# Coarser pacing of the interleaved attention and retention tasks in the mixer

A Trainium2 kernel in Tile, reviewed for correctness before it was run.

## The reference

~~~python
import math
import jax, jax.numpy as jnp
from jax import lax
import numpy as np
D_MODEL = 1024
BATCH = 1
SEQ = 512
DEPTH = 2
HEAD_DIM = 64
ATTN_Q_HEADS = D_MODEL // (2 * HEAD_DIM)
ATTN_KV_HEADS = max(1, ATTN_Q_HEADS // 4)
RET_HEADS = D_MODEL // (2 * HEAD_DIM)
ATTN_WIDTH = ATTN_Q_HEADS * HEAD_DIM
KV_WIDTH = ATTN_KV_HEADS * HEAD_DIM
RET_WIDTH = RET_HEADS * HEAD_DIM
MIX_WIDTH = ATTN_WIDTH + RET_WIDTH
IN_SPLITS = (ATTN_WIDTH,
             ATTN_WIDTH + KV_WIDTH,
             ATTN_WIDTH + 2 * KV_WIDTH,
             ATTN_WIDTH + 2 * KV_WIDTH + RET_WIDTH,
             ATTN_WIDTH + 2 * KV_WIDTH + 2 * RET_WIDTH,
             ATTN_WIDTH + 2 * KV_WIDTH + 3 * RET_WIDTH)
IN_WIDTH = ATTN_WIDTH + 2 * KV_WIDTH + 4 * RET_WIDTH
WINDOW = 128
ATTN_BLOCK = 128
RET_CHUNK = 128
ROPE_THETA = 10000.0
RET_THETA = 10000.0
D_FF = ((8 * D_MODEL // 3 + 127) // 128) * 128
LN_EPS = 1e-5
GN_EPS = 1e-6
DEEPNORM_ALPHA = (2 * DEPTH) ** 0.25
DEEPNORM_BETA = (8 * DEPTH) ** -0.25
kernel_name = "hybrid_swa_sink_retention_macaron_deepnorm"
def layer_norm(x, g, b):
    xf = x.astype(jnp.float32)
    mu = jnp.mean(xf, axis=-1, keepdims=True)
    var = jnp.mean(jnp.square(xf - mu), axis=-1, keepdims=True)
    return ((xf - mu) * lax.rsqrt(var + LN_EPS)).astype(x.dtype) * g + b
def swiglu_ffn(x, w_gu, w_down):
    a, u = jnp.split(x @ w_gu, 2, axis=-1)
    return (jax.nn.silu(a) * u) @ w_down
def rope_tables(seq):
    pos = jnp.arange(seq, dtype=jnp.float32)
    inv_freq = ROPE_THETA ** (-jnp.arange(0, HEAD_DIM, 2, dtype=jnp.float32) / HEAD_DIM)
    ang = pos[:, None] * inv_freq[None, :]
    return jnp.cos(ang), jnp.sin(ang)
def retention_rotation_tables(seq):
    pos = jnp.arange(seq, dtype=jnp.float32)
    ang_freq = 1.0 / (RET_THETA ** jnp.linspace(0.0, 1.0, HEAD_DIM // 2, dtype=jnp.float32))
    ang = pos[:, None] * ang_freq[None, :]
    return jnp.cos(ang), jnp.sin(ang)
def apply_rope(x, cos, sin):
    c = cos[:, None, :].astype(x.dtype)
    s = sin[:, None, :].astype(x.dtype)
    x1, x2 = jnp.split(x, 2, axis=-1)
    return jnp.concatenate([x1 * c - x2 * s, x2 * c + x1 * s], axis=-1)
def apply_pair_rotation(x, cos, sin):
    c = cos[:, None, :].astype(x.dtype)
    s = sin[:, None, :].astype(x.dtype)
    xe = x[..., 0::2]
    xo = x[..., 1::2]
    return jnp.stack([xe * c - xo * s, xo * c + xe * s], axis=-1).reshape(x.shape)
def sliding_window_sink_attention(q, k, v, sinks):
    B, S, Hq, D = q.shape
    Hkv = k.shape[2]
    G = Hq // Hkv
    C = ATTN_BLOCK
    N = S // C
    qb = (q * (HEAD_DIM ** -0.5)).reshape(B, N, C, Hkv, G, D)
    def with_prev_block(t):
        tb = t.reshape(B, N, C, Hkv, D)
        prev = jnp.pad(tb, ((0, 0), (1, 0), (0, 0), (0, 0), (0, 0)))[:, :-1]
        return jnp.concatenate([prev, tb], axis=2)
    kk = with_prev_block(k)
    vv = with_prev_block(v)
    s = jnp.einsum('bnqhgd,bnkhd->bnhgqk', qb, kk).astype(jnp.float32)
    q_idx = jnp.arange(C)[:, None]
    k_rel = jnp.arange(2 * C)[None, :] - C
    rel = q_idx - k_rel
    band = (rel >= 0) & (rel < WINDOW)
    valid = (jnp.arange(N)[:, None] * C + k_rel) >= 0
    mask = band[None, :, :] & valid[:, None, :]
    s = jnp.where(mask[None, :, None, None, :, :], s, -jnp.inf)
    sink = sinks.astype(jnp.float32).reshape(Hkv, G)[None, None, :, :, None, None]
    m = jnp.maximum(jnp.max(s, axis=-1, keepdims=True), sink)
    p = jnp.exp(s - m)
    denom = jnp.sum(p, axis=-1, keepdims=True) + jnp.exp(sink - m)
    o = jnp.einsum('bnhgqk,bnkhd->bnqhgd', (p / denom).astype(v.dtype), vv)
    return o.reshape(B, S, Hq * D)
def multiscale_retention(q, k, v, gate):
    B, S, H, D = q.shape
    C = RET_CHUNK
    N = S // C
    log_gamma = jnp.log1p(-jnp.exp2(-5.0 - jnp.arange(H, dtype=jnp.float32)))
    idx = jnp.arange(C, dtype=jnp.float32)
    diff = idx[:, None] - idx[None, :]
    decay = jnp.where(diff[None] >= 0,
                      jnp.exp(jnp.maximum(diff, 0.0)[None] * log_gamma[:, None, None]), 0.0)
    w_k = jnp.exp((C - 1.0 - idx)[None, :] * log_gamma[:, None])
    w_q = jnp.exp((idx + 1.0)[None, :] * log_gamma[:, None])
    g_chunk = jnp.exp(C * log_gamma)
    qc = q.reshape(B, N, C, H, D)
    kc = k.reshape(B, N, C, H, D)
    vc = v.reshape(B, N, C, H, D)
    scores = jnp.einsum('bnihd,bnjhd->bnhij', qc, kc) * decay
    intra = jnp.einsum('bnhij,bnjhe->bnihe', scores, vc)
    kv = jnp.einsum('bnjhd,hj,bnjhe->bnhde', kc, w_k, vc)
    def step(state, kv_n):
        return state * g_chunk[None, :, None, None] + kv_n, state
    init = jnp.zeros((B, H, D, D), dtype=kv.dtype)
    _, states = lax.scan(step, init, jnp.moveaxis(kv, 1, 0))
    states = jnp.moveaxis(states, 0, 1)
    cross = jnp.einsum('bnihd,hi,bnhde->bnihe', qc, w_q, states)
    o = (intra + cross).reshape(B, S, H, D).astype(jnp.float32)
    mu = jnp.mean(o, axis=-1, keepdims=True)
    var = jnp.mean(jnp.square(o - mu), axis=-1, keepdims=True)
    o = ((o - mu) * lax.rsqrt(var + GN_EPS)).reshape(B, S, H * D).astype(gate.dtype)
    return jax.nn.silu(gate) * o
def hybrid_mixer(x, w_in, w_out, sinks, rope_cos, rope_sin, ret_cos, ret_sin):
    B, S, _ = x.shape
    h = x @ w_in
    qa, ka, va, qr, kr, vr, gr = jnp.split(h, IN_SPLITS, axis=-1)
    qa = apply_rope(qa.reshape(B, S, ATTN_Q_HEADS, HEAD_DIM), rope_cos, rope_sin)
    ka = apply_rope(ka.reshape(B, S, ATTN_KV_HEADS, HEAD_DIM), rope_cos, rope_sin)
    va = va.reshape(B, S, ATTN_KV_HEADS, HEAD_DIM)
    y_attn = sliding_window_sink_attention(qa, ka, va, sinks)
    qr = apply_pair_rotation(qr.reshape(B, S, RET_HEADS, HEAD_DIM), ret_cos, ret_sin)
    kr = apply_pair_rotation(kr.reshape(B, S, RET_HEADS, HEAD_DIM), ret_cos, ret_sin) * (HEAD_DIM ** -0.5)
    y_ret = multiscale_retention(qr, kr, vr.reshape(B, S, RET_HEADS, HEAD_DIM), gr)
    return jnp.concatenate([y_attn, y_ret], axis=-1) @ w_out
def setup_inputs(seed: int = 0) -> dict:
    key = jax.random.key(seed)
    ks = jax.random.split(key, 16)
    f32 = jnp.float32
    x = jax.random.normal(ks[0], (BATCH, SEQ, D_MODEL), f32)
    col_scale = jnp.concatenate([
        jnp.ones((ATTN_WIDTH + KV_WIDTH,), f32),
        jnp.full((KV_WIDTH,), DEEPNORM_BETA, f32),
        jnp.ones((2 * RET_WIDTH,), f32),
        jnp.full((RET_WIDTH,), DEEPNORM_BETA, f32),
        jnp.ones((RET_WIDTH,), f32)])
    w_in = jax.random.normal(ks[1], (DEPTH, D_MODEL, IN_WIDTH), f32) * (D_MODEL ** -0.5) * col_scale
    w_out = jax.random.normal(ks[2], (DEPTH, MIX_WIDTH, D_MODEL), f32) * (MIX_WIDTH ** -0.5) * DEEPNORM_BETA
    attn_sinks = 0.5 * jax.random.normal(ks[3], (DEPTH, ATTN_Q_HEADS), f32)
    ffn1_w_gu = jax.random.normal(ks[4], (DEPTH, D_MODEL, 2 * D_FF), f32) * (D_MODEL ** -0.5) * DEEPNORM_BETA
    ffn1_w_down = jax.random.normal(ks[5], (DEPTH, D_FF, D_MODEL), f32) * (D_FF ** -0.5) * DEEPNORM_BETA
    ffn2_w_gu = jax.random.normal(ks[6], (DEPTH, D_MODEL, 2 * D_FF), f32) * (D_MODEL ** -0.5) * DEEPNORM_BETA
    ffn2_w_down = jax.random.normal(ks[7], (DEPTH, D_FF, D_MODEL), f32) * (D_FF ** -0.5) * DEEPNORM_BETA
    ln1_g = 1.0 + 0.02 * jax.random.normal(ks[8], (DEPTH, D_MODEL), f32)
    ln1_b = 0.02 * jax.random.normal(ks[9], (DEPTH, D_MODEL), f32)
    ln2_g = 1.0 + 0.02 * jax.random.normal(ks[10], (DEPTH, D_MODEL), f32)
    ln2_b = 0.02 * jax.random.normal(ks[11], (DEPTH, D_MODEL), f32)
    ln3_g = 1.0 + 0.02 * jax.random.normal(ks[12], (DEPTH, D_MODEL), f32)
    ln3_b = 0.02 * jax.random.normal(ks[13], (DEPTH, D_MODEL), f32)
    return {"x": x, "w_in": w_in, "w_out": w_out, "attn_sinks": attn_sinks,
            "ffn1_w_gu": ffn1_w_gu, "ffn1_w_down": ffn1_w_down,
            "ffn2_w_gu": ffn2_w_gu, "ffn2_w_down": ffn2_w_down,
            "ln1_g": ln1_g, "ln1_b": ln1_b, "ln2_g": ln2_g, "ln2_b": ln2_b,
            "ln3_g": ln3_g, "ln3_b": ln3_b}
def reference(x, w_in, w_out, attn_sinks, ffn1_w_gu, ffn1_w_down, ffn2_w_gu, ffn2_w_down,
              ln1_g, ln1_b, ln2_g, ln2_b, ln3_g, ln3_b):
    S = x.shape[1]
    rope_cos, rope_sin = rope_tables(S)
    ret_cos, ret_sin = retention_rotation_tables(S)
    for l in range(DEPTH):
        x = layer_norm(DEEPNORM_ALPHA * x + 0.5 * swiglu_ffn(x, ffn1_w_gu[l], ffn1_w_down[l]),
                       ln1_g[l], ln1_b[l])
        x = layer_norm(DEEPNORM_ALPHA * x + hybrid_mixer(x, w_in[l], w_out[l], attn_sinks[l],
                                                         rope_cos, rope_sin, ret_cos, ret_sin),
                       ln2_g[l], ln2_b[l])
        x = layer_norm(DEEPNORM_ALPHA * x + 0.5 * swiglu_ffn(x, ffn2_w_gu[l], ffn2_w_down[l]),
                       ln3_g[l], ln3_b[l])
    return x
_drawn_inputs = setup_inputs
def setup_inputs(seed=0):
    import zlib
    import numpy as np
    out = dict(_drawn_inputs(seed))
    spreads = {}
    factors = {}
    for name, (base, spread) in spreads.items():
        noise = np.random.default_rng([zlib.crc32(name.encode()), seed]).standard_normal(out[name].shape)
        drawn = base * np.exp(spread * noise) if base else spread * noise
        out[name] = __import__('jax').numpy.asarray(drawn.astype(out[name].dtype))
    for name, factor in factors.items():
        out[name] = (out[name] * factor).astype(out[name].dtype)
    return out
~~~

## The kernel before

This version passed the check below.

Parts that the change does not touch are left out, as marked.

~~~python
import math
from contextlib import ExitStack
import concourse.bass as bass
from concourse import mybir
from concourse.masks import make_identity
F32 = mybir.dt.float32
F32R = mybir.dt.float32r
AF = mybir.ActivationFunctionType
ALU = mybir.AluOpType
AX = mybir.AxisListType
PSUM = bass.MemoryType.PSUM
DEPTH = 2
SEQ = 512
D = 1024
DFF = 2816
P = 128
KC = D // P
NFP = DFF // 256
NF = DFF // P
NT = SEQ // P
HD = 64
ALPHA = (2 * DEPTH) ** 0.25
LN_EPS = 1e-5
GN_EPS = 1e-6
SCALE = HD ** -0.5
TAIL = 2
FIRSTKEY = (0, 0)
GROUPS = 5
HALF = 2 * GROUPS
FIRST = 2 * HALF
PAIRS = [(m, min(4, HALF - m)) for m in range(0, HALF, 4)]
UBUFS = 6
AHEAD = 8
LOOK = 6
DELAY = (5, 5, 9, 9)
STEPS = ((4, 2, 2), (3, 2, 3), (3, 3, 2), (3, 2, 2))
QA, KA, VA, QR, KR, VR, GR = 0, 512, 640, 768, 1280, 1792, 2304
SYNC = mybir.DependencyInfo(mybir.DependencyClass.Sync, mybir.DependencyReason.DATA)
NOSYNC = mybir.DependencyInfo(mybir.DependencyClass.NoSync, mybir.DependencyReason.DATA)
class Weights:
    def __init__(self, T, items):
        self.T, self.items = T, items
        self.emitted = self.taken = self.out = 0
        self.ready = []
        self.raws = {}
        self.last = {raw: i for i, (raw, _, _, _) in enumerate(items)}
    def pump(self, most=None):
        while self.emitted < len(self.items) and self.emitted < self.taken + LOOK:
            if most is not None and self.emitted >= most:
                return
            raw, load, pool, cut = self.items[self.emitted]
            if pool is None and self.out >= UBUFS:
                return
            if raw is not None:
                self.load(raw, load)
            if pool is None:
                self.out += 1
                hi, lo = self.T.units()
            else:
                hi, lo = pool()
            self.ready.append(cut(self.raws.get(raw), hi, lo))
            self.emitted += 1
            held = sum(self.last[r] >= self.emitted for r in self.raws)
            for r2, l2, _, _ in self.items[self.emitted : self.emitted + AHEAD]:
                if held == 2:
                    break
                if r2 is not None and r2 not in self.raws:
                    self.load(r2, l2)
                    held += 1
    def load(self, raw, fn):
        if raw not in self.raws:
            self.raws[raw] = fn()
    def take(self):
        self.out += 1
        return self.T.units()
    def get(self):
        self.pump()
        self.taken += 1
        return self.ready.pop(0)
    def done(self, n=1):
        self.out -= n
        self.pump()
class Trunk:
    def __init__(self, tc, ctx):
        self.tc, self.nc = tc, tc.nc
        self.n = 0
        self.now = 0
        self.pin = True
        self.tasks = []
        self.later = []
        self.pace = None
        self.full = None
        self.powers = {}
        self.halves = 2
        nc = self.nc
        self.base = ctx.enter_context(tc.tile_pool(name="base", bufs=1))
        self.rawp = ctx.enter_context(tc.tile_pool(name="rawp", bufs=2))
        self.near = ctx.enter_context(tc.tile_pool(name="near", bufs=1))
        nc.gpsimd.memset(self.near.tile([P, 16], F32, name="apart"), 0.0)
        self.unit = ctx.enter_context(tc.tile_pool(name="unit", bufs=UBUFS))
        self.small = ctx.enter_context(tc.tile_pool(name="small", bufs=3))
        self.psum = ctx.enter_context(tc.tile_pool(name="psum", bufs=8, space=PSUM))
        nc.gpsimd.memset(self.small.tile([P, 8], F32, tag="behind", name="behind", bufs=1), 0.0)
        self.ident = self.base.tile([P, P], F32, name="ident")
        make_identity(nc, self.ident)
        self.mhalf = self.base.tile([P, 8], F32, name="mhalf")
        nc.vector.memset(self.mhalf, -0.5)
        self.stats = [self.base.tile([P, 2, 8], F32, name=f"st{i}") for i in range(3)]
        self.norms = 0
        self.xh = self.base.tile([P, KC, SEQ], F32R, name="xh")
        self.xl = self.base.tile([P, KC, SEQ], F32R, name="xl")
        self.Y = self.base.tile([P, NT, D], F32, name="Y")
    def spawn(self, gen, delay=0):
        task = [self.now + delay, gen]
        self.tasks.append(task)
        return task
    def run(self, task):
        w = next(task[1], None)
        if w is None:
            self.tasks.remove(task)
            return False
        task[0] = self.now + w
        return True
    def step(self):
        self.now += 1
        for task in list(self.tasks):
            while task in self.tasks and task[0] <= self.now:
                self.run(task)
    def finish(self, tasks):
        for task in tasks:
            while task in self.tasks:
                self.run(task)
    def nm(self, s):
        self.n += 1
        return f"{s}_{self.n}"
    def ps(self):
        return self.psum.tile([P, 512], F32, tag="ps", name=self.nm("ps"))
    def raw(self):
        return self.rawp.tile([P, 2048], F32, tag="raw", name=self.nm("raw"))
    def units(self, pool=None, tag="u", bufs=None):
        pool = pool or self.unit
        kw = {} if bufs is None else {"bufs": bufs}
        hi = pool.tile([P, 1024], F32R, tag=tag + "h", name=self.nm("uh"), **kw)
        lo = pool.tile([P, 1024], F32R, tag=tag + "l", name=self.nm("ul"), **kw)
        return hi, lo
    def split(self, hi, lo, src):
        a = self.nc.scalar.copy(hi, src)
        b = self.low = self.nc.vector.tensor_sub(lo, src, hi.bitcast(F32))
        if self.pin:
            self.tc.keep_in_program_order(a)
            self.tc.keep_in_program_order(b)
    def fetch(self, dst, src):
        ins = self.nc.sync.dma_start(dst, src)
        if self.pace is not None:
            self.tc.add_manual_dep(ins.ins, self.pace.ins.name, SYNC, reason="the queues are for the sums first")
    def mm3(self, out, a, b, start, stop, **kw):
        (ah, al), (bh, bl) = a, b
        mm, keep = self.nc.tensor.matmul, self.tc.keep_in_program_order
        keep(mm(out, ah, bh, start=start, stop=False, **kw))
        keep(mm(out, ah, bl, start=False, stop=False, **kw))
        keep(mm(out, al, bh, start=False, stop=stop, **kw))
    def chain(self, ins, prev):
        if prev is not None:
            self.tc.add_manual_dep(ins.ins, prev.ins.name, NOSYNC, reason="bank order")
        return ins
    def cols_item(self, w, c0, key):
        def load():
            v = self.raw().rearrange("p (k c) -> p k c", k=KC)
            src = w[:, c0 : c0 + 256].rearrange("(k p) c -> p k c", p=P)
            if self.later is not None:
                self.later.append(lambda: self.nc.sync.dma_start(v[:, :, P:], src[:, :, P:]))
                for k0 in range(0, KC, KC // (1 if self.later[1:] else 2)):
                    k1 = k0 + KC // (1 if self.later[1:] else 2)
                    self.nc.sync.dma_start(v[:, k0:k1, :P], src[:, k0:k1, :P])
            else:
                self.fetch(v, src)
            return v
        def cut(c):
            def go(v, hi, lo):
                self.pace = None
                hv, lv = (t.rearrange("p (k c) -> p k c", k=KC) for t in (hi, lo))
                src, h = v[:, :, c * P : (c + 1) * P], KC // 2
                if self.halves:
                    self.halves -= 1
                    self.split(hv[:, :h], lv[:, :h], src[:, :h])
                    self.rest = lambda: self.split(hv[:, h:], lv[:, h:], src[:, h:])
                    if not self.halves:
                        self.rest()
                else:
                    self.split(hv, lv, src)
                return hv, lv
            return go
        return [(key, load, None, cut(c)) for c in range(2)]
    def pair_item(self, w, c0, key):
        load = self.cols_item(w, c0, key)[0][1]
        def cut(c):
            def go(v, hi, lo):
                r = v[:, :, c * P : (c + 1) * P].rearrange("p k (h i e) -> p k h i e", h=2, e=2)
                h5, l5 = (t.rearrange("p (k h e i) -> p k h e i", k=KC, h=2, e=2) for t in (hi, lo))
                for e in range(2):
                    self.split(h5[:, :, :, e, :], l5[:, :, :, e, :], r[:, :, :, :, e])
                return [t.rearrange("p (k c) -> p k c", k=KC) for t in (hi, lo)]
            return go
        return [(key, load, None, cut(c)) for c in range(2)]
    def heads_item(self, w, cp, key):
        def load():
            v = self.raw().rearrange("p (k v e) -> p k v e", k=KC, v=2)
            for kv in range(2):
                c0 = QA + kv * 256 + cp * P
                self.nc.sync.dma_start(v[:, :, kv, :], w[:, c0 : c0 + P].rearrange("(k p) c -> p k c", p=P))
            return v
        def cut(c):
            def go(v, hi, lo):
                h4, l4 = (t.rearrange("p (k v e) -> p k v e", k=KC, v=2) for t in (hi, lo))
                self.split(h4, l4, v[:, :, :, c * HD : (c + 1) * HD])
                return [t.rearrange("p (k c) -> p k c", k=KC) for t in (hi, lo)]
            return go
        return [(key, load, None, cut(c)) for c in range(2)]
    def wide_item(self, w, c0, kh, key):
        def load():
            v = self.raw().rearrange("p (k c) -> p k c", k=4)
            self.nc.sync.dma_start(v, w[kh * 512 : (kh + 1) * 512, c0 : c0 + 512].rearrange("(k p) c -> p k c", p=P))
            return v
        def cut(j):
            def go(v, hi, lo):
                hv, lv = (t.rearrange("p (k c) -> p k c", k=2) for t in (hi, lo))
                self.split(hv, lv, v[:, 2 * j : 2 * j + 2, :])
                return hv, lv
            return go
        return [(key, load, None, cut(j)) for j in range(2)]
    def rows_item(self, w, r0, key, pools, heads=False):
        def load():
            v = self.raw().rearrange("p (c n) -> p c n", c=2)
            if heads:
                for kv in range(2):
                    q0 = kv * 256 + r0 // 2
                    self.nc.sync.dma_start(v[kv * HD : (kv + 1) * HD],
                                           w[q0 : q0 + P, :].rearrange("(c p) n -> p c n", p=HD))
            else:
                self.fetch(v, w[r0 : r0 + 256, :].rearrange("(c p) n -> p c n", p=P))
            return v
        def cut(c):
            def go(v, hi, lo):
                self.split(hi, lo, v[:, c, :])
                return hi, lo
            return go
        return [(key, load, pools[c], cut(c)) for c in range(2)]
    def seven_items(self, a, u):
        sums = {}
        def blocks(v):
            h = KC // 2
            return v[:, :h, :P], v[:, h:, :P], v[:, :h, P:], v[:, h:, P:]
        def wide(t):
            return t.rearrange("p (k c) -> p k c", k=KC)
        def first(v, hi, lo):
# ... lines 256 to 258 left out
        def s12(q):
            def go(v, hi, lo):
                s = sums[q] = self.spool.tile([P, 4, KC // 2, P], F32, tag="S", name=self.nm("S"), bufs=2)
# ... lines 262 to 298 left out
    def down_items(self, w, key, tail):
        R = {}
# ... lines 301 to 304 left out
        def begin(i, m, place, go):
            def f(*args):
# ... lines 307 to 309 left out
                R[i, m] = pool.tile([P, n, 512], F32, tag=tag, name=self.nm("R"), bufs=2)
# ... lines 311 to 415 left out
    def load_ln(self, pool, g, b, tag="ln", bufs=None):
        kw = {} if bufs is None else {"bufs": bufs}
        gb = pool.tile([P, 2, D], F32, tag=tag, name=self.nm("ln"), **kw)
# ... lines 419 to 421 left out
    def norm(self, t, halves, gb, out=None, delay=4, scale=(ALPHA, ALPHA)):
# ... lines 423 to 432 left out
        mv = self.small.tile([P, 3], F32, tag="mv", name=self.nm("mv"))
# ... lines 434 to 436 left out
        rs = self.small.tile([P, 1], F32, tag="rs", name=self.nm("rs"))
# ... lines 438 to 449 left out
    def ffn(self, g_, b, out=None):
        nc, tc, W = self.nc, self.tc, self.W
        with ExitStack() as ctx:
            hpool = ctx.enter_context(tc.tile_pool(name=self.nm("ffnh"), bufs=1))
            self.spool = ctx.enter_context(tc.tile_pool(name=self.nm("ffns"), bufs=1))
            gctx = ExitStack()
            gp = self.gpool = gctx.enter_context(tc.tile_pool(name=self.nm("ffng"), bufs=1))
            hT = hpool.tile([P, NF, SEQ], F32, name=self.nm("hT"))
            H = KC // 2
            Th = gp.tile([P, 4, H, 256], F32R, name=self.nm("Th"))
            Tl = gp.tile([P, 4, H, 256], F32R, name=self.nm("Tl"))
            x = hT[:, NF - KC :, :]
            B = [[x[:, i * H : (i + 1) * H, j * 256 : (j + 1) * 256] for j in range(2)] for i in range(2)]
            spare = hT[:, NF - KC - H : NF - KC, :256]
            def whole(i):
# ... lines 465 to 467 left out
                tc.add_manual_dep(ins.ins, self.powers[2 + i].ins.name, NOSYNC, reason="the norm first")
# ... lines 469 to 496 left out
            def glu7(fp):
                A, B, C, Q = [], [], [], []
                for m in range(2):
                    A.append(self.ps())
                    B.append(self.ps())
                    Q.append(gp.tile([P, 3, 256], F32, tag="Q", name=self.nm("Q"), bufs=4))
# ... lines 503 to 533 left out
                s21 = gp.tile([P, 256], F32, tag="s21", name=self.nm("s21"), bufs=2)
# ... lines 535 to 543 left out
            def gate(f, a, u, t0, t1):
                sa = gp.tile([P, 768], F32, tag="Q", name=self.nm("Q"), bufs=4)
# ... lines 546 to 614 left out
            pool = self.fpool = ctx.enter_context(tc.tile_pool(name=self.nm("ffnd"), bufs=1))
# ... lines 616 to 628 left out
            s1 = pool.tile([P, 4, 256], F32, tag="tlh", name=self.nm("s1"), bufs=TAIL)
            def after(ins, *ij):
                tc.add_manual_dep(ins.ins, self.lows[0, (ij,)].ins.name, NOSYNC, reason="splits first")
# ... lines 632 to 642 left out
            def operands():
# ... lines 644 to 655 left out
                    yield from operand(part(m, 1, 0))
                room = pool.tile([P, 2, TAIL, 512], F32R, tag="hr", name=self.nm("hr"), bufs=2)
                self.split(room[:, 0], room[:, 1], hT[:, FIRST:, :])
                for q in range(TAIL):
                    yield room[:, 0, q : q + 1], room[:, 1, q : q + 1]
                for m in ms:
                    yield from operand(part(m, 1, 1))
            def seventh(banks, u, h, new, groups=(0, 1)):
                for i in groups:
                    ts = slice(i * P, (i + 1) * P)
                    for f in range(2):
                        self.mm3(banks[i], (h[0][:, f, ts], h[1][:, f, ts]), (u[0][:, f, :], u[1][:, f, :]),
                                 new and f == 0, False, skip_group_check=True)
                self.step()
            def down(f, u, h, t, q):
                ts = slice(t * P, (t + 1) * P)
                hs = slice(q * 512, (q + 1) * 512)
                self.mm3(acc[t][q], (h[0][:, 0, ts], h[1][:, 0, ts]), (u[0][:, hs], u[1][:, hs]), False, f == NF - 1,
                         skip_group_check=True)
            split = operands()
            ahead = [(hv[0][:, g], hv[1][:, g]) for g in range(2)] + [next(split)]
            def take():
                u, h = W.get(), ahead.pop(0)
                ahead.append(next(split, None))
                return u, h
            low, high = [acc[t][0] for t in (2, 3)], [acc[t][1] for t in (2, 3)]
            left, right = [acc[t][0] for t in (0, 1)], [acc[t][1] for t in (0, 1)]
            def into(banks, t0, q, scale, sign=ALU.add):
                for i, b_ in enumerate(banks):
                    y = self.Y[:, t0 + i, q * 512 : (q + 1) * 512]
                    nc.vector.scalar_tensor_tensor(out=y, in0=y, scalar=scale, in1=b_, op0=ALU.mult, op1=sign)
            def tail(t):
                for q in range(2):
                    for i, (u, h) in enumerate(last):
                        down(FIRST + i, u, h, t, q)
                    self.step()
                self.norm(t, acc[t], gb, out, DELAY[t], (1.0 if t < 2 else ALPHA, 1.0))
            for n, (banks, new, more) in enumerate((
                    (left, True, None), (low, True, (0, 0, ALPHA)), (high, True, (0, 1, ALPHA)),
                    (low, False, (0, 1, 1.0, ALU.subtract)), (right, True, None),
                    (low, False, (2, 1, ALPHA, ALU.subtract)), (low, False, None))):
                if n == 6:
                    last = [take() for _ in range(TAIL)]
                    self.pend = []
                    for t in range(2):
                        tail(t)
                    if out is not None:
                        continue
                if n == 4:
                    gb = self.load_ln(pool, g_, b)
                for g in range(GROUPS):
                    u, h = take()
                    seventh(banks, u, h, new and g == 0)
                    if more and g == GROUPS - 1:
                        into(banks, *more)
                    W.done(2 if n == 0 and g == 1 else 1)
            us = [take() for _ in range(GROUPS)] if out is not None else []
            for t in range(2, NT):
                for u, h in us:
                    seventh(low, u, h, False, (t - 2,))
                tail(t)
            W.done(len(us))
    def big(self, shape, dt=F32):
        return self.mpool.tile(shape, dt, tag="t4k", name=self.nm("b"), bufs=8)
    def out_units(self):
        return self.big([P, 1024], F32R), self.big([P, 1024], F32R)
    def tmp(self, tag, bufs, dt=F32):
        return self.cpool.tile([P, 512], dt, tag=tag, name=self.nm(tag), bufs=bufs)
    def mixer(self, sinks, cst, g, b):
        nc, tc, W = self.nc, self.tc, self.W
        with ExitStack() as ctx:
            cp = self.cpool = ctx.enter_context(tc.tile_pool(name=self.nm("mixc"), bufs=1))
            pool = self.mpool = ctx.enter_context(tc.tile_pool(name=self.nm("mix"), bufs=1))
            self.c = {}
            c = self.c
            def const(name, tag=None):
                ap = cst[name]
                c[name] = cp.tile(list(ap.shape), F32, tag=tag or name, name=self.nm(name))
                nc.sync.dma_start(c[name], ap)
            const("ropeC", "cos")
            const("ropeS", "sin")
            for name in ("band", "causal", "diag", "rsc"):
                const(name)
            sk = c["sk"] = cp.tile([P, 8], F32, name=self.nm("sk"))
            nc.sync.dma_start(sk, sinks.partition_broadcast(P))
            c["nsk"] = cp.tile([P, 8], F32, name=self.nm("nsk"))
            nc.vector.tensor_scalar_mul(c["nsk"], sk, -1.0)
            self.kT = [self.tmp("qk", 6, F32R) for _ in range(2)]
            vaT = self.tmp("rr", 10)
            va = self.va = cp.tile([P, NT, P], F32, name=self.nm("va"))
            self.qT = [[self.big([P, 2, SEQ], F32R) for _ in range(2)] for _ in range(2)]
            self.O = pool.tile([P, NT, 512], F32, name=self.nm("O"))
            yah = pool.tile([P, 4, SEQ], F32R, name=self.nm("yah"))
            yal = pool.tile([P, 4, SEQ], F32R, name=self.nm("yal"))
            self.ya = (yah, yal)
            vr = self.vr = pool.tile([P, NT, 512], F32, tag="vr", name=self.nm("vr"))
            def emit_T(kind, u, t0, t1):
                n = t1 - t0
                b_ = self.ps()
                self.projs(b_[:, :n], u, t0, t1)
                C, S = c["ropeC"][:, t0:t1], c["ropeS"][:, t0:t1]
                if kind == "v":
                    nc.scalar.copy(vaT[:, t0:t1], b_[:, :n])
                    return
                r_ = self.tmp("rr", 10)
                self.rotate(r_[:, :n], b_, C, S, n)
                if kind == "k":
                    hi, lo = (x[:, t0:t1] for x in self.kT)
                else:
                    hi, lo = (x[:, kind % 2, t0:t1] for x in self.qT[kind // 2])
                self.split(hi, lo, r_[:, :n])
            first = [(kind, W.get()) for kind in ("k", "v", 0, 1, 2)]
            self.finish(self.pend[:2])
            for kind, u in first:
                if kind in (1, 2):
                    self.finish([self.pend[1 + kind]])
                emit_T(kind, u, 0, 256)
            self.pend = []
            for kind, u in first:
                emit_T(kind, u, 256, SEQ)
                W.done()
            emit_T(3, W.get(), 0, SEQ)
            W.done()
            const("retC", "cos")
            const("retS", "sin")
            b_ = self.ps()
            for n in range(NT):
                nc.tensor.transpose(b_[:, n * P : (n + 1) * P], vaT[:, n * P : (n + 1) * P], self.ident)
            nc.scalar.copy(va, b_.rearrange("p (n c) -> p n c", n=NT))
            att, ret = [], []
            us = [W.get() for _ in range(4)]
            for t in range(NT):
                acc = self.ps()
                self.proj_tok(acc, us, t)
                if t == 0:
                    for n in range(NT):
                        att.append(self.spawn(self.attention(n), 5 * n))
                nc.scalar.copy(vr[:, t, :], acc)
            W.done(4)
            for pp in range(2):
                kq = [[None, None], [None, None]]
                for i in range(2):
                    for cc in range(2):
                        b_ = self.ps()
                        self.projs(b_, W.get(), 0, SEQ)
                        W.done()
                        dst = self.tmp("qk", 6)
                        self.rotate(dst, b_, c["retC"], c["retS"], SEQ)
                        kq[cc][i] = dst
                        if i:
                            p = pp * 2 + cc
                            ret.append(self.spawn(self.retention(p, kq[cc][1], kq[cc][0]), STEPS[p][0]))
            us = [W.get() for _ in range(4)]
            gates = []
            for t in range(NT):
                acc = self.ps()
                self.proj_tok(acc, us, t)
                sg = self.tmp("rr", 10)
                nc.scalar.activation(sg, acc, AF.Silu)
                gates.append(sg)
                if t == 2:
                    self.finish(att)
            W.done(4)
            def gated(t):
                nc.vector.tensor_mul(gates[t], gates[t], self.O[:, t, :])
                yield 1
                self.to_xT(gates[t], t, 0)
            wo = [W.get() for _ in range(8)]
            self.pend = []
            accs = {}
            def half(t, part):
                ts = slice(t * P, (t + 1) * P)
                if part == 0:
                    accs[t] = [self.ps() for _ in range(2)]
                yh, yl = (self.xh, self.xl) if part else self.ya
                for cc in range(4):
                    j = part * 4 + cc
                    for h in range(2):
                        hs = slice(h * 512, (h + 1) * 512)
                        self.mm3(accs[t][h], (yh[:, cc, ts], yl[:, cc, ts]), (wo[j][0][:, hs], wo[j][1][:, hs]),
                                 j == 0, j == 7)
                    if cc % 2:
                        self.step()
                if part:
                    self.norm(t, accs[t], gb)
            half(0, 0)
            self.finish(ret)
            gb = self.load_ln(pool, g, b, "vr")
            gd = [self.spawn(gated(t), 2 * t) for t in range(NT)]
            half(1, 0)
            for t in range(NT):
                self.finish([gd[t]])
                half(t, 1)
                if t + 2 < NT:
                    half(t + 2, 0)
            W.done(4)
    def rotate(self, dst, src, C, S, n):
        nc = self.nc
        sw = self.tmp("sw", 2)
        for q in range(4):
            o = q ^ 1
            nc.scalar.copy(sw[q * 32 : q * 32 + 32, :n], src[o * 32 : o * 32 + 32, :n])
        nc.vector.tensor_mul(dst, src[:, :n], C)
        nc.gpsimd.tensor_mul(sw[:, :n], sw[:, :n], S)
        nc.vector.tensor_add(dst, dst, sw[:, :n])
    def attention(self, n):
        nc = self.nc
        c = self.c
        k0 = max(n - 1, 0) * P
        nk = (n + 1) * P - k0
        nb = nk // P
        ns = slice(n * P, (n + 1) * P)
        mm = nc.tensor.matmul
        s = [self.big([P, 4, 2 * P]) for _ in range(2)]
        for c2 in range(2):
            sb = [self.ps().rearrange("p (c k) -> p c k", c=2) for _ in range(2)]
            q, k = self.qT[c2], self.kT
            for cc in range(2):
                for i, (qi, ki) in enumerate(((0, 0), (0, 1), (1, 0))):
                    for kv in range(2):
                        pr = slice(kv * HD, (kv + 1) * HD)
                        mm(sb[kv][:, cc, :nk], q[qi][pr, cc, ns], k[ki][pr, k0 : k0 + nk], start=i == 0, stop=i == 2)
            for kv in range(2):
                nc.vector.tensor_tensor(out=s[kv][:, c2 * 2 : c2 * 2 + 2, :nk], in0=sb[kv][:, :, :nk],
                                        in1=c["band"][:, None, 2 * P - nk :].to_broadcast([P, 2, nk]), op=ALU.min)
        for kv in range(2):
            hs = slice(kv * 4, kv * 4 + 4)
            den = self.small.tile([P, 4], F32, tag="den", name=self.nm("den"))
            m = self.small.tile([P, 4], F32, tag="m", name=self.nm("m"))
            nc.vector.tensor_reduce(out=m, in_=s[kv][:, :, :nk], op=ALU.max, axis=AX.X)
            nc.vector.scalar_tensor_tensor(out=m, in0=m, scalar=-SCALE, in1=c["nsk"][:, hs], op0=ALU.mult, op1=ALU.min)
            es = self.small.tile([P, 4], F32, tag="es", name=self.nm("es"))
            nc.vector.tensor_add(es, m, c["sk"][:, hs])
            for cc in range(4):
                nc.scalar.activation(s[kv][:, cc, :nk], s[kv][:, cc, :nk], AF.Exp, bias=m[:, cc : cc + 1], scale=SCALE,
                                     accum_out=den[:, cc : cc + 1])
            nc.scalar.activation(es, es, AF.Exp)
            nc.vector.tensor_add(den, den, es)
            nc.vector.reciprocal(den, den)
            for cc in range(4):
                nc.scalar.activation(s[kv][:, cc, :nk], s[kv][:, cc, :nk], AF.Copy, scale=den[:, cc : cc + 1])
            yield 3
        pT = []
        for kv in range(2):
            pT.append(self.big([P, 2, 512]))
            for kb in range(nb):
                tb = self.ps()
                for cc in range(4):
                    nc.tensor.transpose(tb[:, cc * P : (cc + 1) * P], s[kv][:, cc, kb * P : (kb + 1) * P], self.ident)
                nc.scalar.copy(pT[kv][:, kb, :], tb)
            yield 1 + kv
        yb = self.ps()
        for kb in range(nb):
            blk = n - nb + 1 + kb
            for kv in range(2):
                cs = slice(kv * HD, (kv + 1) * HD)
                mm(yb[cs, :], self.va[:, blk, cs], pT[kv][:, kb, :], start=kb == 0, stop=kb == nb - 1)
        self.split(self.ya[0][:, :, ns], self.ya[1][:, :, ns], yb.rearrange("p (c q) -> p c q", c=4))
    def retention(self, p, qT, kT):
        nc = self.nc
        c, vr, O = self.c, self.vr, self.O
        cj, wk, wq, g128 = (c["rsc"][:, i, :] for i in range(4))
        hp = slice(2 * p, 2 * p + 2)
        ST = []
        banks = [self.ps() for _ in range(2)]
        for n in range(NT):
            ns = slice(n * P, (n + 1) * P)
            for h, sb in enumerate(banks):
                pr = slice(h * HD, (h + 1) * HD)
                nc.tensor.matmul(sb[:, ns], kT[pr, ns], qT[pr, ns], start=True, stop=True)
        for h, sb in enumerate(banks):
            st = self.tmp("rr", 10).rearrange("p (n i) -> p n i", n=NT)
            nc.vector.scalar_tensor_tensor(out=st, in0=sb.rearrange("p (n i) -> p n i", n=NT),
                                           scalar=cj[:, 2 * p + h : 2 * p + h + 1],
                                           in1=c["causal"][:, None, :].to_broadcast([P, NT, P]),
                                           op0=ALU.mult, op1=ALU.mult)
            ST.append(st)
        kb = self.ps()
        for n in range(NT - 1):
            ns = slice(n * P, (n + 1) * P)
            nc.tensor.transpose(kb[:, ns], kT[:, ns], self.ident)
        N3 = (NT - 1) * P
        kw = self.tmp("rr", 10)[:, :N3]
        nc.vector.tensor_tensor(out=kw.rearrange("p (n h e) -> p n h e", n=NT - 1, h=2),
                                in0=kb[:, :N3].rearrange("p (n h e) -> p n h e", n=NT - 1, h=2),
                                in1=wk[:, None, hp, None].to_broadcast([P, NT - 1, 2, HD]), op=ALU.mult)
        yield STEPS[p][1]
        kvb = self.ps()
        for n in range(NT - 1):
            ns = slice(n * P, (n + 1) * P)
            nc.tensor.matmul(kvb[:, ns], kw[:, ns], vr[:, n, p * P : (p + 1) * P], start=True, stop=True)
        st = self.tmp("rr", 10)[:, :N3].rearrange("p (n e) -> p n e", n=NT - 1)
        nc.vector.tensor_tensor(out=st, in0=kvb[:, :N3].rearrange("p (n e) -> p n e", n=NT - 1),
                                in1=c["diag"][:, None, :].to_broadcast([P, NT - 1, P]), op=ALU.mult)
        for n in range(1, NT - 1):
            nc.vector.scalar_tensor_tensor(out=st[:, n, :], in0=st[:, n - 1, :], scalar=g128[:, p : p + 1],
                                           in1=st[:, n, :], op0=ALU.mult, op1=ALU.add)
        yield STEPS[p][2]
        ob = self.ps()
        prev = None
        for n in range(NT):
            ns = slice(n * P, (n + 1) * P)
            if n:
                ins = nc.tensor.matmul(ob[:, ns], qT[:, ns], st[:, n - 1, :], start=True, stop=False)
                prev = self.chain(ins, prev)
            for h in range(2):
                o0 = n * P + h * HD
                ins = nc.tensor.matmul(ob[:, o0 : o0 + HD], ST[h][:, n, :],
                                       vr[:, n, p * P + h * HD : p * P + (h + 1) * HD],
                                       start=n == 0, stop=n == 0 or h == 1)
                prev = self.chain(ins, prev)
        G = 2 * NT
        oc = self.tmp("rr", 10).rearrange("p (n h e) -> p n h e", n=NT, h=2)
        nc.vector.tensor_tensor(out=oc, in0=ob.rearrange("p (n h e) -> p n h e", n=NT, h=2),
                                in1=wq[:, None, hp, None].to_broadcast([P, NT, 2, HD]), op=ALU.mult)
        ocg = oc.rearrange("p n h e -> p (n h) e")
        mu = self.small.tile([P, G], F32, tag="gmu", name=self.nm("gmu"))
# ... lines 973 to 978 left out
        var = self.small.tile([P, G], F32, tag="gvar", name=self.nm("gvar"))
# ... lines 980 to 985 left out
def build(tc, x, w_in, w_out, sinks, f1gu, f1d, f2gu, f2d, l1g, l1b, l2g, l2b, l3g, l3b, cst, out):
    with ExitStack() as ctx:
        T = Trunk(tc, ctx)
# ... lines 989 to 1048 left out
_INS = ['x', 'w_in', 'w_out', 'attn_sinks', 'ffn1_w_gu', 'ffn1_w_down', 'ffn2_w_gu', 'ffn2_w_down',
        'ln1_g', 'ln1_b', 'ln2_g', 'ln2_b', 'ln3_g', 'ln3_b']
_OUTS = [((1, SEQ, D), 'float32')]
def kernel(**inputs):
# ... lines 1053 to 1059 left out
    for name in _INS:
        a = _np.ascontiguousarray(inputs[name])
        arrays[f"in_{name}_dram"] = a
        args.append(nc.dram_tensor(f"in_{name}_dram", a.shape, _mybir.dt.from_np(a.dtype), kind="ExternalInput").ap())
    for name, a in tables().items():
        arrays[f"c_{name}_dram"] = a
        cst[name] = nc.dram_tensor(f"c_{name}_dram", a.shape, _mybir.dt.from_np(a.dtype), kind="ExternalInput").ap()
    out = nc.dram_tensor("out_0_dram", _OUTS[0][0], F32, kind="ExternalOutput").ap()
# ... lines 1068 to 1072 left out
~~~

## The change

The mixer feeds attention and retention work between the projection matmuls through `Trunk.step`. The change adds a `beat`: while it is 2, due tasks run only on every second step, so side work reaches the engines in larger batches and projection matmuls run longer without interruption. The beat is set before the retention-value projections and returned to 1 once the retention tasks are finished. The arithmetic is meant to stay the same; only the order of emission changes.

~~~diff
--- before.py
+++ after.py
@@ -85,8 +85,9 @@
         self.tc, self.nc = tc, tc.nc
         self.n = 0
         self.now = 0
         self.pin = True
+        self.beat = 1
         self.tasks = []
         self.later = []
         self.pace = None
         self.full = None
@@ -122,8 +123,10 @@
         task[0] = self.now + w
         return True
     def step(self):
         self.now += 1
+        if self.now % self.beat:
+            return
         for task in list(self.tasks):
             while task in self.tasks and task[0] <= self.now:
                 self.run(task)
     def finish(self, tasks):
@@ -781,8 +784,9 @@
             b_ = self.ps()
             for n in range(NT):
                 nc.tensor.transpose(b_[:, n * P : (n + 1) * P], vaT[:, n * P : (n + 1) * P], self.ident)
             nc.scalar.copy(va, b_.rearrange("p (n c) -> p n c", n=NT))
+            self.beat = 2
             att, ret = [], []
             us = [W.get() for _ in range(4)]
             for t in range(NT):
                 acc = self.ps()
@@ -839,8 +843,9 @@
                 if part:
                     self.norm(t, accs[t], gb)
             half(0, 0)
             self.finish(ret)
+            self.beat = 1
             gb = self.load_ln(pool, g, b, "vr")
             gd = [self.spawn(gated(t), 2 * t) for t in range(NT)]
             half(1, 0)
             for t in range(NT):
~~~

## The check

The check is the build for the chip, then a run in the instruction-level simulator with its race detector on. The run must end, and the outputs must be finite and agree with the reference within bounds. The ways it can end:

A. it passes
B. a data race: two accesses to the same memory (SBUF, PSUM or DRAM) that nothing orders, a PSUM bank conflict among them
C. a semaphore race: a wait that different increments can meet, or an increment or clear that is not ordered with a wait and can change what the wait sees
D. deadlock or hang: instructions wait on each other for ever, whether the build finds the cycle, the simulator stops, or the run times out
E. NaN or inf turns up in an output or on the way
F. wrong values: finite, but they differ from the reference by more than the check allows
G. a read of memory that was never written or still holds another tile's data, or an access out of bounds
H. the build refuses the kernel: no space, an operand or instruction that the hardware rules do not allow, or a check of the builder such as low-precision accumulation
I. the chip stops the program with an error

## The review, before the run

**What changes.** No operand, shape or flag changes. The generators are emitted later and in bunches. The risk lies in the tags whose tiles are first written in code order: `t4k` (8), `qk` (6), `rr` (10) and `ps` (8).

**Step count (assumed).** `projs` and `proj_tok` are not shown. `half` steps every four `mm3`, so two steps per projection are assumed. With the spawn at s, the value projections end at s+6. The eight key/query projections end at s+22, and the gate loop covers s+23 to s+30.

**Attention timing.** The yields are 3, 3, 1, 2 and the starts are spaced by `5 * n`.
- Before: block 0 runs at 1, 4, 7, 8, 10 and block 3 at 15, 18, 21, 22, 24. At most two blocks are in flight, and block 3 writes both `pT` tiles by s+22, before the gate weights are taken.
- After: every odd wait rounds up, so a block lasts 12 steps. Block 3 runs at 16, 20, 24, 26, 28 (even parity) or 15, 19, 23, 25, 27 (odd parity). Its `pT` tiles now come after `us = [W.get() for _ in range(4)]` of the gates.

**`t4k` among the attention blocks.** Four slots hold `qT` until block 3's scores. With even parity three blocks overlap, and block 2's `s` tiles are written in code before block 0's second `pT`. This still resolves. Transposes of `s` into PSUM free the `s` slots before the copies need slots. `yb` can be opened with `pT[0]` alone. About seven banks are held at worst. The weight splits needed meanwhile were emitted before the pinned split of `yb`. It is tight but not circular.

**`t4k` against the output weights: least trust.** `out_units` takes two `t4k` tiles per unit. The final `W.done(4)` suggests that four of the eight `wo` units use the unit pool and four use `out_units`, which is eight tiles, the whole tag. Numbering mixer items from 0, gates are 18–21 and `wo` 22–29. The test `self.emitted < self.taken + LOOK` lets item 22 out after the seventh key/query projection, 23 after the eighth, and 24–26 during the gate `get` calls. The `UBUFS` test does not stop items that have their own pool.

If items 22–25 are the `out_units` ones, all eight tiles precede block 3's `pT` tiles in first-write order. The last two take the slots of block 3's `s` tiles once these are transposed, and `pT` then has no slot. The output-weight tiles are released only after `half(3, ...)`, which reads `ya` from block 3. That is a cycle. `finish(att)` at `t == 2` comes too late to prevent it. The old timing avoided it because `pT` came before items 23–25.

The pool order is in unseen lines. Releasing the units only after the last `half(t, 1)` suggests that the unit-pool ones belong to the retention part, with `out_units` first. If the pools alternate or the unit pool comes first, at most six such tiles precede `pT` and it fits.

**Checked and found safe.**
- `qk`: the fifth key/query tile is written after block 3's scores in code, so `kT` slots come free. The seventh and eighth reuse the `kT` operands of retention 0 and 1, last read by s+18.
- `rr`: the peak is about ten, and `ST` and `st` are free once `ob` is in PSUM.
- PSUM: no task holds a bank over a yield, and `chain` still orders the `ob` accumulation.
- `small`: `den`, `m` and `es` live inside one segment.
- Completeness: `finish(att)` and `finish(ret)` still run before `ya` and `O` are read, and `beat` returns to 1 before `gated` is spawned.
- Races and semaphores: the framework adds the waits that tile accesses need, except between TensorE instructions, and here the two row tiles write PSUM tiles of their own, so reordering adds no unordered pair.
- Values: the same instructions run on the same operands, and nothing unwritten is read.

**Chances.** A 0.37, B 0.01, C 0.01, D 0.55, E 0.01, F 0.02, G 0.01, H 0.02, I 0.00.

Forecast: D

## The result

The version deadlocked.

~~~text
DeadlockException: Deadlock detected!
Tile ln_714_5313 (needed by I-5314, InstDMACopy from kernel.py::156) is waiting for a slot of tag 'vr' of pool 'mix_429' (bufs=1); all of that tag's slots are held by vr_449_3640.
Tile uh_701_5259 (needed by I-5261, InstTensorCopy from kernel.py::150) is waiting for a slot of tag 'uh' of pool 'unit' (bufs=6); all of that tag's slots are held by uh_564_4529, uh_576_4602, uh_600_4727, uh_617_4813, uh_652_4987, uh_698_5253.
Tile b_655_5016 (needed by I-5022, InstTensorCopy from kernel.py::910) is waiting for a slot of tag 't4k' of pool 'mix_429' (bufs=8); all of that tag's slots are held by b_635_4912, b_636_4913, b_642_4962, b_643_4963, b_647_4977, b_648_4978, b_649_4981, b_650_4982.
Tile raw_705_5267 (needed by I-5268, InstDMACopy from kernel.py::156) is waiting for a slot of tag 'raw' of pool 'rawp' (bufs=2); all of that tag's slots are held by raw_651_4985, raw_700_5257.
If the tiles on a line above must be live at the same time, raise bufs= for their tag or give some of them another tag.
  line 1073, in kernel: with _tile.TileContext(nc) as tc:
~~~

## The repair

A later version passed the same check. Against the failing version:

~~~diff
--- before.py
+++ after.py
@@ -27,19 +27,19 @@
 FIRSTKEY = (0, 0)
 GROUPS = 5
 HALF = 2 * GROUPS
 FIRST = 2 * HALF
 PAIRS = [(m, min(4, HALF - m)) for m in range(0, HALF, 4)]
 UBUFS = 6
 AHEAD = 8
 LOOK = 6
 DELAY = (5, 5, 9, 9)
-STEPS = ((4, 2, 2), (3, 2, 3), (3, 3, 2), (3, 2, 2))
+STEPS = ((4, 2, 2), (3, 2, 3), (3, 3, 2), (2, 2, 2))
 QA, KA, VA, QR, KR, VR, GR = 0, 512, 640, 768, 1280, 1792, 2304
 SYNC = mybir.DependencyInfo(mybir.DependencyClass.Sync, mybir.DependencyReason.DATA)
 NOSYNC = mybir.DependencyInfo(mybir.DependencyClass.NoSync, mybir.DependencyReason.DATA)
 class Weights:
     def __init__(self, T, items):
         self.T, self.items = T, items
         self.emitted = self.taken = self.out = 0
         self.ready = []
         self.raws = {}
@@ -80,19 +80,18 @@
     def done(self, n=1):
         self.out -= n
         self.pump()
 class Trunk:
     def __init__(self, tc, ctx):
         self.tc, self.nc = tc, tc.nc
         self.n = 0
         self.now = 0
         self.pin = True
-        self.beat = 1
         self.tasks = []
         self.later = []
         self.pace = None
         self.full = None
         self.powers = {}
         self.halves = 2
         nc = self.nc
         self.base = ctx.enter_context(tc.tile_pool(name="base", bufs=1))
         self.rawp = ctx.enter_context(tc.tile_pool(name="rawp", bufs=2))
@@ -118,20 +117,18 @@
     def run(self, task):
         w = next(task[1], None)
         if w is None:
             self.tasks.remove(task)
             return False
         task[0] = self.now + w
         return True
     def step(self):
         self.now += 1
-        if self.now % self.beat:
-            return
         for task in list(self.tasks):
             while task in self.tasks and task[0] <= self.now:
                 self.run(task)
     def finish(self, tasks):
         for task in tasks:
             while task in self.tasks:
                 self.run(task)
     def nm(self, s):
         self.n += 1
@@ -779,27 +776,26 @@
                 W.done()
             emit_T(3, W.get(), 0, SEQ)
             W.done()
             const("retC", "cos")
             const("retS", "sin")
             b_ = self.ps()
             for n in range(NT):
                 nc.tensor.transpose(b_[:, n * P : (n + 1) * P], vaT[:, n * P : (n + 1) * P], self.ident)
             nc.scalar.copy(va, b_.rearrange("p (n c) -> p n c", n=NT))
-            self.beat = 2
             att, ret = [], []
             us = [W.get() for _ in range(4)]
             for t in range(NT):
                 acc = self.ps()
                 self.proj_tok(acc, us, t)
                 if t == 0:
                     for n in range(NT):
-                        att.append(self.spawn(self.attention(n), 5 * n))
+                        att.append(self.spawn(self.attention(n), (0, 5, 10, 14)[n]))
                 nc.scalar.copy(vr[:, t, :], acc)
             W.done(4)
             for pp in range(2):
                 kq = [[None, None], [None, None]]
                 for i in range(2):
                     for cc in range(2):
                         b_ = self.ps()
                         self.projs(b_, W.get(), 0, SEQ)
                         W.done()
@@ -838,19 +834,18 @@
                         hs = slice(h * 512, (h + 1) * 512)
                         self.mm3(accs[t][h], (yh[:, cc, ts], yl[:, cc, ts]), (wo[j][0][:, hs], wo[j][1][:, hs]),
                                  j == 0, j == 7)
                     if cc % 2:
                         self.step()
                 if part:
                     self.norm(t, accs[t], gb)
             half(0, 0)
             self.finish(ret)
-            self.beat = 1
             gb = self.load_ln(pool, g, b, "vr")
             gd = [self.spawn(gated(t), 2 * t) for t in range(NT)]
             half(1, 0)
             for t in range(NT):
                 self.finish([gd[t]])
                 half(t, 1)
                 if t + 2 < NT:
                     half(t + 2, 0)
             W.done(4)
@@ -893,28 +888,28 @@
             nc.vector.tensor_add(es, m, c["sk"][:, hs])
             for cc in range(4):
                 nc.scalar.activation(s[kv][:, cc, :nk], s[kv][:, cc, :nk], AF.Exp, bias=m[:, cc : cc + 1], scale=SCALE,
                                      accum_out=den[:, cc : cc + 1])
             nc.scalar.activation(es, es, AF.Exp)
             nc.vector.tensor_add(den, den, es)
             nc.vector.reciprocal(den, den)
             for cc in range(4):
                 nc.scalar.activation(s[kv][:, cc, :nk], s[kv][:, cc, :nk], AF.Copy, scale=den[:, cc : cc + 1])
-            yield 3
+            yield 3 + kv
         pT = []
         for kv in range(2):
             pT.append(self.big([P, 2, 512]))
             for kb in range(nb):
                 tb = self.ps()
                 for cc in range(4):
                     nc.tensor.transpose(tb[:, cc * P : (cc + 1) * P], s[kv][:, cc, kb * P : (kb + 1) * P], self.ident)
                 nc.scalar.copy(pT[kv][:, kb, :], tb)
-            yield 1 + kv
+        yield 2
         yb = self.ps()
         for kb in range(nb):
             blk = n - nb + 1 + kb
             for kv in range(2):
                 cs = slice(kv * HD, (kv + 1) * HD)
                 mm(yb[cs, :], self.va[:, blk, cs], pT[kv][:, kb, :], start=kb == 0, stop=kb == nb - 1)
         self.split(self.ya[0][:, :, ns], self.ya[1][:, :, ns], yb.rearrange("p (c q) -> p c q", c=4))
     def retention(self, p, qT, kT):
         nc = self.nc
~~~

## Which parts matter

Each of these was run through the same check:

- only the part of the repair at lines 36 to 36 (from `STEPS = ((4, 2, 2), (3, 2, 3), (3, 3, 2), (3, 2, 2))`) of the failing version: deadlocked, as before
- only the part of the repair at lines 127 to 788 (from `if self.now % self.beat:`) of the failing version: passed the check
- only the part of the repair at lines 796 to 796 (from `att.append(self.spawn(self.attention(n), 5 * n))`) of the failing version: deadlocked ("DeadlockException: Deadlock detected! / Tile b_653_4995 (needed by I-4997, InstTensorTensor from kernel.py::151) is waiting for a slot of tag 't4k' of pool 'mix_429' (bufs=8); all of that tag's slots are held by b_635_4912, b_636_4913, b_641_4957, b_645_4975, b_646_4976, b_650_4990, b_651_4991, b_652_4994. / Tile raw_705_5267 (needed by I-5268, InstDMACopy from kernel.py::156) is waiting for a slot of tag 'raw' of pool 'rawp' (bufs=2); all of that tag's slots are held by raw_622_4834, raw_700_5257.")
- only the part of the repair at lines 847 to 847 (from `self.beat = 1`) of the failing version: deadlocked, as before
- only the part of the repair at lines 902 to 911 (from `yield 3`) of the failing version: deadlocked, as before

## Why

**The fault.** `self.beat = 2` with `if self.now % self.beat: return` delays the attention tasks but not the weight queue. `Weights.pump` keeps emitting output-weight units as `W.get()` and `W.done()` are called. Both draw on tag `t4k` (`bufs=8`): `out_units` takes two tiles per unit, and each `pT` tile is a `self.big`.

**The waiter.** `b_655_5016` is needed by I-5022 at line 910, `nc.scalar.copy(pT[kv][:, kb, :], tb)`. The numbers fit: tile 5016, bank 5017, four transposes 5018 to 5021, copy 5022.

**The holders.** The eight slots are held by four pairs: 635/636, 642/643, 647/648 and 649/650. Each fits an `out_units` pair. For example, 4977 and 4978 are tiles, 4979 and 4980 leave room for the two instructions of `split`, then come 4981 and 4982. The next unit, `uh_652_4987`, is from the unit pool, so four `out_units` units fill the tag.

**Code order.** All eight holders come before `b_655`.
- Between the second and third pairs lie three names and, after the split, eleven numbers. That fits a raw tile with one DMA, then `dst` and `rotate` (nine numbers), so the third and fourth pairs fall in the gates' `us = [W.get() for _ in range(4)]`.
- After `uh_652` and its split come 25 numbers, which fits one bank and 24 matmuls. Then comes `b_655`.

**Which block.** The run of line 796 alone changes only block 3's delay, 15 to 14. The gap between the first two pairs then grows by thirteen numbers and three names: one `pT` tile plus two times a bank, four transposes and a copy. That is `b_641_4957`. It identifies the delayed tile as block 3's. It is probably `pT[0]`, since no other `pT` tile is held.

**The cycle.** `b_655` waits for a slot. The output weights hold all eight until `half` has used them up to `t = 3`. `half(3, 0)` reads block 3's columns of `ya`, which are split from `yb`, which needs `pT`. The `uh`, `raw` and `vr` waiters (5259, 5267, 5313) all come later in code. They look like consequences; their exact chains are not settled.

**Steps.** On the review's assumption of two steps per projection, block 3's `pT` segments ran at s+21 and s+22 before the change, ahead of the gate weights. With the beat on even parity they run at s+24 and s+26. With delay 14 they run at s+22 and s+24, and the tool agrees: `b_641` gets a slot ahead of the last three pairs, and `b_653`, the last `lo` tile, starves instead.

**The repair.** Lines 127 to 788, which drop the parity test and `self.beat = 2`, passed alone. They put the attention tasks back on every step, so the order of first writes is again the one that fitted. This is a cure, because the cycle is gone. The slot budget itself is unchanged, so it still depends on step counts.

The other parts each deadlocked alone. `STEPS` concerns only retention. Line 847 resets the beat after the damage. The yields regroup the two `pT` tiles, but under the beat they still come too late. Delay 14 alone moves the deadlock to another tile. Their value in the final version is not shown to concern this fault.

**Not settled.** The number of steps in `projs` and `proj_tok`, and the parity of the spawn, lie in lines not printed.

## On a chip

The build stops at the `TileContext` exit, so no program reaches a chip. The shortage is real and not merely a checker's objection: by the code, eight live weight tiles fill the tag and cannot be released before a ninth tile is written. That rests on the code and the tool message; no chip run is shown.

## The review in hindsight

The review named the cause and chose the right letter. The deciding step was to set the pace of `pump` against the delayed tasks: "24–26 during the gate `get` calls", and then "all eight tiles precede block 3's `pT` tiles in first-write order". The tile numbers bear out both. Two pairs and `uh_652` follow the last `rotate`-sized gap, and the waiter is a `pT` copy after them.

It also saw that `finish(att)` at `t == 2` "comes too late", and that the older order had `pT` ahead of items 23–25.

The assignment of pools to the output weights stood in lines left out. Inferring `out_units` first from the final `W.done(4)` was sound, and the message confirms it. The 0.37 left on a pass reflects that open point fairly. No real flaw shows in the chain that led to the forecast.

## What to carry to other kernels

When a change delays one producer of tiles, list every other producer on the same tag and check whether it was delayed too. Here tasks paced by `step` slipped behind a weight prefetcher paced by `get`, and the prefetcher took all eight slots. Write out the order of first writes before and after the change, and ask whether the earlier tiles can be released without the later one. Shifting one start by a step may only move the deadlock to another tile, as the run of line 796 alone did.
